# A change to a kernel

A Trainium2 kernel in Tile. Each change is traced through the code before it is run; then its result is given, and at the end why.

## The inputs

From the reference program:

~~~python
D_MODEL = 1024
BATCH = 1
SEQ = 512
DEPTH = 2
BLOCK = 128
HEAD_DIM = 64
N_HEADS_FOX = 16
N_HEADS_DIL = 16
WIDTH_FOX = N_HEADS_FOX * HEAD_DIM
WIDTH_DIL = N_HEADS_DIL * HEAD_DIM
DIL_PATTERNS = ((128, 1), (512, 4), (2048, 16))
N_HEADS_RET = 4
RET_QK_DIM = 256
RET_V_DIM = 512
RET_CHUNK = 128
ROT_BASE = 10000.0
EPS = 1e-6
NEG = -1e30
N_EVEN = (DEPTH + 1) // 2
N_ODD = DEPTH // 2
EVEN_IN = 4 * WIDTH_FOX + N_HEADS_FOX + 4 * WIDTH_DIL
EVEN_MIX = WIDTH_FOX + WIDTH_DIL
ODD_IN = 2 * N_HEADS_RET * RET_QK_DIM + 2 * N_HEADS_RET * RET_V_DIM
ODD_MIX = N_HEADS_RET * RET_V_DIM
kernel_name = "hybrid_fox_dilated_retention_trunk"
f32 = jnp.float32
_drawn_inputs = setup_inputs
def setup_inputs(seed: int = 0) -> dict:
    key = jax.random.key(seed)
    ks = jax.random.split(key, 12)
    x = jax.random.normal(ks[0], (BATCH, SEQ, D_MODEL), f32)
    even_norm = 1.0 + 0.02 * jax.random.normal(ks[1], (N_EVEN, D_MODEL), f32)
    even_w_in = jax.random.normal(ks[2], (N_EVEN, D_MODEL, EVEN_IN), f32) * D_MODEL ** -0.5
    even_b_f = jax.random.uniform(ks[3], (N_EVEN, N_HEADS_FOX), f32, 1.0, 5.0)
    even_w_out = jax.random.normal(ks[4], (N_EVEN, EVEN_MIX, D_MODEL), f32) * EVEN_MIX ** -0.5
    odd_norm = 1.0 + 0.02 * jax.random.normal(ks[5], (N_ODD, D_MODEL), f32)
    odd_w_in = jax.random.normal(ks[6], (N_ODD, D_MODEL, ODD_IN), f32) * D_MODEL ** -0.5
    odd_w_out = jax.random.normal(ks[7], (N_ODD, ODD_MIX, D_MODEL), f32) * ODD_MIX ** -0.5
    final_norm = 1.0 + 0.02 * jax.random.normal(ks[8], (D_MODEL,), f32)
    return {"x": x, "even_norm": even_norm, "even_w_in": even_w_in, "even_b_f": even_b_f,
            "even_w_out": even_w_out, "odd_norm": odd_norm, "odd_w_in": odd_w_in,
            "odd_w_out": odd_w_out, "final_norm": final_norm}
def setup_inputs(seed=0):
    import zlib
    import numpy as np
    out = dict(_drawn_inputs(seed))
    spreads = {}
    factors = {'even_norm': 6.559,
     'final_norm': 8.992,
     'odd_norm': 8.0,
     'odd_w_in': 2.768,
     'odd_w_out': 2.772}
    for name, (base, spread) in spreads.items():
        noise = np.random.default_rng([zlib.crc32(name.encode()), seed]).standard_normal(out[name].shape)
        drawn = base * np.exp(spread * noise) if base else spread * noise
        out[name] = __import__('jax').numpy.asarray(drawn.astype(out[name].dtype))
    for name, factor in factors.items():
        out[name] = (out[name] * factor).astype(out[name].dtype)
    return out
~~~

## The kernel

This version passes the check below. Parts that the changes do not touch are left out, as marked.

~~~python
from contextlib import ExitStack
import numpy as np
import concourse.bass as bass
from concourse import mybir
from concourse._compat import with_exitstack
F32 = mybir.dt.float32
F32R = mybir.dt.float32r
AF = mybir.ActivationFunctionType
ALU = mybir.AluOpType
PSUM = bass.MemoryType.PSUM
P = 128
S = 512
D = 1024
KT = D // P
NT = S // P
EPS = 1e-6
# ... lines 17 to 19 left out
MASKED = 1e30
OFF = (0, 128, 384, 768)
OFFT = (0, 512, 896, 1152)
TRI = 1280
def _tables():
    p = np.arange(P)[:, None]
    g = np.arange(S)[None, :]
    ident = np.eye(P, dtype=np.float32)
    d = p - g + 384
    mult = ((d >= 0) & (d <= 128)).astype(np.int64)
    mult += (d >= 0) & (d % 4 == 0)
    mult += (d >= 0) & (d % 16 == 0)
    dil = np.where(mult > 0, -np.log(np.maximum(mult, 1).astype(np.float64)), MASKED).astype(np.float32)
    causal = np.where(np.arange(P)[None, :] <= p, 0.0, MASKED).astype(np.float32)
    half = 128
    inv = (np.float32(1.0) / (np.float32(10000.0) ** np.linspace(0.0, 1.0, half, dtype=np.float32))).astype(np.float32)
# ... lines 36 to 49 stand in the diff
    keep = ctx.enter_context(tc.tile_pool(name="keep", bufs=1))
    wp = ctx.enter_context(tc.tile_pool(name="wp", bufs=3))
    sm = ctx.enter_context(tc.tile_pool(name="sm", bufs=4))
    pp = ctx.enter_context(tc.tile_pool(name="pp", bufs=3, space=PSUM))
    ps_s = ctx.enter_context(tc.tile_pool(name="ps_s", bufs=2, space=PSUM))
    ps_t = ctx.enter_context(tc.tile_pool(name="ps_t", bufs=2, space=PSUM))
    ps_o = ctx.enter_context(tc.tile_pool(name="ps_o", bufs=1, space=PSUM))
    def r32(ap):
        return ap.bitcast(F32)
    xres = keep.tile([P, NT, D], F32, name="xres")
    xT = keep.tile([P, 2, KT, S], F32R, name="xT")
    xsrc = x[0].rearrange("(t p) d -> p t d", p=P)
    ident = keep.tile([P, P], F32, name="ident")
    dma(out=ident, in_=ident_d)
    dma(out=xres[:, 0, :], in_=xsrc[:, 0, :])
# ... lines 65 to 67 left out
    def norm_gain(g_row, pool_, tag):
        g = pool_.tile([P, D], F32, tag=tag, name="gain")
        dma(out=g, in_=g_row.partition_broadcast(P))
        return g
    def rstd_of(v):
        sd = sm.tile([P, 1], F32, tag="sd", name="sd")
        act.activation(sd, v, AF.Sqrt)
        r = sm.tile([P, 1], F32, tag="rs", name="rs")
        dve.reciprocal(r, sd)
        e = sm.tile([P, 1], F32, tag="re", name="re")
        dve.scalar_tensor_tensor(e, r, v, r, ALU.mult, ALU.mult)
        dve.tensor_scalar(e, e, -0.5, 1.5, ALU.mult, ALU.add)
        dve.tensor_tensor(r, r, e, ALU.mult)
        return r
    def row_scale(t, junk):
# ... lines 83 to 85 left out
        dve.tensor_scalar(v, ss, 1.0 / D, EPS, ALU.mult, ALU.add)
        return rstd_of(v)
    H = D // 2
    def half_stats(st, t, c, junk):
        ss = sm.tile([P, 1], F32, tag="ss", name="ss")
        act.activation(junk, xres[:, t, c * H:(c + 1) * H], AF.Square, accum_out=ss)
        v = sm.tile([P, 1], F32, tag="var", name="var")
        dve.tensor_scalar(v, ss, 1.0 / D, st["v"] if c else EPS, ALU.mult, ALU.add)
        st["v"] = v
        if c:
            st["r"] = rstd_of(v)
    def rms(t, gain, dst):
        dve.scalar_tensor_tensor(dst, xres[:, t, :], row_scale(t, dst), gain, ALU.mult, ALU.mult)
    def split(hi, lo, src, scale=1.0):
        act.activation(hi, src, AF.Copy, scale=scale)
        if scale == 1.0:
            dve.tensor_tensor(lo, src, r32(hi), ALU.subtract)
        else:
            dve.scalar_tensor_tensor(lo, src, scale, r32(hi), ALU.mult, ALU.subtract)
    def transpose_tile(t, xn):
        for q in range(2):
            ps = ps_t.tile([P, 4, P], F32, tag="t", name="ps_xt")
            for k in range(4):
                kt = 4 * q + k
# ... lines 110 to 129 stand in the diff
                l4 = l.rearrange("p k (two f) -> p k two f", two=2)
# ... lines 131 to 152 stand in the diff
                h, l = weights()
                for b in range(2):
                    for k in range(4):
                        kt = kc * 4 + k
                        cs = slice(b * P, (b + 1) * P)
                        three(ps[b], h[:, k, cs], l[:, k, cs], xT[:, 0, kt, :], xT[:, 1, kt, :],
                              kt == 0, kt == KT - 1)
                        if kt == KT - 1:
                            done(b, ps[b])
# ... lines 162 to 168 stand in the diff
            for o in range(NT if by_tile else 2):
                if not by_tile:
                    ws.append(weights())
                for i in range(2 if by_tile else NT):
                    t, kc = (o, i) if by_tile else (i, o)
                    h, l = ws[kc]
                    for k in range(4):
                        kt = kc * 4 + k
                        ts_ = slice(t * P, (t + 1) * P)
                        three(ps[t // 2][:, t % 2, :], xT[:, 0, kt, ts_], xT[:, 1, kt, ts_], h[:, k, :], l[:, k, :],
                              kt == 0 and t % 2 == 0, kt == KT - 1 and t % 2 == 1)
                        if kt == KT - 1 and t % 2 == 1:
                            done(t // 2, ps[t // 2])
                        yield 1.5 * MM
# ... lines 183 to 189 stand in the diff
            for k in range(nk):
                h, l = ws[k // 2]
                yh, yl = y(k // 2)
                ts_ = slice(t * P, (t + 1) * P)
                three(ps, yh[:, k % 2, ts_], yl[:, k % 2, ts_], h[:, k % 2, :], l[:, k % 2, :], k == 0, k == nk - 1)
                if k == nk - 1:
                    xr = xres[:, t, cq * 512:(cq + 1) * 512]
                    dve.tensor_tensor(xr, ps, xr, ALU.add)
                    if by_tile:
                        by_tile(t, cq)
                yield 3 * MM
        def work():
            if by_tile is None:
                for cq in range(2):
                    ws = [weights() for _ in range(nc_)]
                    for t in range(NT):
                        yield from one(t, cq, ws)
            else:
                ws = [[weights() for _ in range(nc_)] for cq in range(2)]
                for t in range(NT):
# ... lines 210 to 215 stand in the diff
        flow = (c for f in fillers for c in f[1])
        for i, step in enumerate(steps):
            step()
            share = upto[i] if upto else (i + 1) / n
            while spent < total * share - 0.3:
                c = next(flow, None)
                if c is None:
                    break
                spent += c
        for _ in flow:
            pass
    win, win1 = even_w_in[0], odd_w_in[0]
# ... lines 228 to 245 stand in the diff
        qp = l0.enter_context(tc.tile_pool(name="qp", bufs=5))
        gp = l0.enter_context(tc.tile_pool(name="gp", bufs=2))
        ap_ = l0.enter_context(tc.tile_pool(name="ap", bufs=4))
        dil = cst.tile([P, S], F32, name="dil")
        causal = cst.tile([P, P], F32, name="causal")
        bf = cst.tile([32, 1], F32, name="bf")
        pool.memset(bf, 0.0)
        def load_constants():
            dma(out=dil, in_=dil_d)
            dma(out=causal, in_=causal_d)
            dma(out=bf[0:16, :], in_=even_b_f.rearrange("o h -> h o"))
        c_th = cst.tile([P, NT, 16], F32, name="c_th")
        c_dram = l0.enter_context(tc.tile_pool(name="cdram", bufs=1, space=bass.MemoryType.DRAM)).tile(
            [16, S], F32, name="c_dram")
        def forget_gates():
            c_hs = ap_.tile([16, S], F32, tag="bias", name="c_hs", bufs=3)
            raw = cst.tile([P, KT, 16], F32, name="fw")
            dma(out=raw, in_=win[:, 4096:4112].rearrange("(k p) c -> p k c", p=P))
            hl = cst.tile([P, KT, 32], F32R, name="fwhl")
            split(hl[:, :, 0:16], hl[:, :, 16:32], raw)
            pf = pp.tile([P, S], F32, tag="p", name="pfa")
            for kt in range(KT):
                pe.matmul(pf[0:32, :], lhsT=hl[:, kt, :], rhs=xT[:, 0, kt, :], start=kt == 0, stop=False)
                pe.matmul(pf[0:16, :], lhsT=hl[:, kt, 0:16], rhs=xT[:, 1, kt, :], start=False, stop=kt == KT - 1)
            z = ap_.tile([32, S], F32, tag="cs", name="fz", bufs=2)
            act.activation(z, pf[0:32, :], AF.Identity, bias=bf, scale=1.0)
            zt = ps_t.tile([P, NT, 32], F32, tag="t", name="ps_zt")
            for t in range(NT):
                pe.transpose(zt[:, t, :], z[:, t * P:(t + 1) * P], ident[0:32, 0:32])
            def tl(n):
                return sm.tile([P, NT * 16], F32, tag="fgate", name=n, bufs=6)
            zz = tl("f_z")
            zz3 = zz.rearrange("p (t h) -> p t h", t=NT)
            dve.tensor_copy(zz3, zt[:, :, 16:32])
            dve.tensor_tensor(zz3, zt[:, :, 0:16], zz3, ALU.add)
            nz = tl("f_nz")
            dve.tensor_scalar(nz, zz, -1.0, None, ALU.mult)
# ... lines 283 to 308 left out
            zero = ap_.tile([16, S], F32, tag="cs", name="zero16", bufs=2)
# ... lines 310 to 316 left out
        def evac_k(store):
            def done(b, ps):
                ka = qp.tile([P, S], F32R, tag="k", name="ka", bufs=6)
                kb = qp.tile([P, S], F32R, tag="k", name="kb", bufs=6)
                kl = qp.tile([P, S], F32R, tag="kl", name="kl", bufs=1)
                split(ka, kl, ps)
                dma(out=r32(kb[64:128, :]), in_=r32(kl[64:128, :]))
                dma(out=r32(kb[0:64, :]), in_=r32(ka[64:128, :]))
                dma(out=r32(ka[64:128, :]), in_=r32(kl[0:64, :]))
                store.extend([ka, kb])
            return done
        def evac_q(store):
            def done(b, ps):
                qa = qp.tile([P, 2, S], F32R, tag="q", name="qa")
                qb = qp.tile([P, 2, S], F32R, tag="q", name="qb")
                split(qa[:, 0, :], qa[:, 1, :], ps, scale=-0.125)
                dma(out=r32(qb[64:128, :, :]), in_=r32(qa[64:128, :, :]))
                dma(out=r32(qb[0:64, 0, :]), in_=r32(qa[64:128, 1, :]))
                dma(out=r32(qb[0:64, 1, :]), in_=r32(qa[64:128, 0, :]))
                dma(out=r32(qa[64:128, 0, :]), in_=r32(qa[0:64, 1, :]))
                dma(out=r32(qa[64:128, 1, :]), in_=r32(qa[0:64, 0, :]))
                store.extend([qa, qb])
            return done
        def evac_v(store):
            def done(b, ps):
                if b == 0:
                    store.append(gp.tile([P, NT, 4, P], F32R, tag="v", name="v"))
                src = ps.rearrange("p t (h d) -> p t h d", d=64)
                vv = store[0][:, 2 * b:2 * b + 2]
                split(vv[:, :, 0::2, 0:64], vv[:, :, 0::2, 64:128], src[:, :, 0::2, :])
                split(vv[:, :, 1::2, 64:128], vv[:, :, 1::2, 0:64], src[:, :, 1::2, :])
            return done
        def evac_gate(store):
            def done(b, ps):
                if b == 0:
                    store.append(gp.tile([P, 2, S], F32, tag="gate", name="gate"))
                dve.tensor_copy(store[0][:, b, :], ps)
                if b == 1:
                    act.activation(store[0], store[0], AF.Silu)
            return done
        def softmax_block(hs, i):
# ... lines 358 to 363 left out
            st = sm.tile([P, 3], F32, tag="st", name="st", bufs=8)
# ... lines 365 to 371 left out
        def transpose_block(hs, j):
# ... lines 373 to 376 left out
            th = ap_.tile([P, n], F32R, tag=f"pth{j}", name="pth", bufs=1)
# ... lines 378 to 380 left out
        def pv_block(hs, j):
# ... lines 382 to 385 left out
            th, tl = hs["pt"][j]
            pe.matmul(po[:, j * P:S], lhsT=v, rhs=th[:, 0:n], start=(j == 0), stop=False)
            pe.matmul(po[:, j * P:S], lhsT=v, rhs=tl[:, 0:n], start=False, stop=(j == NT - 1))
        def finish_head(hs):
            g, (pair, e), po = hs["g"], divmod(hs["hd"], 2), hs["o"]
            if e == 0:
                g["y"] = ap_.tile([P, S], F32, tag="y", name="y", bufs=1)
                g["tmp"] = ap_.tile([P, S], F32, tag="tmp", name="tmp", bufs=1)
# ... lines 394 to 396 left out
            y, tmp = g["y"], g["tmp"]
# ... lines 398 to 401 left out
                pool.tensor_tensor(y, y, g["gate"][0][:, pair, :], ALU.mult)
                split(g["yh"][:, pair, :], g["yl"][:, pair, :], y)
        def fox_bias(head):
            made = {}
            def make(i):
                if "cs" not in made:
                    made["cs"] = ap_.tile([P, S], F32, tag="cs", name="cs", bufs=2)
# ... lines 409 to 411 left out
                pool.tensor_scalar(row[:, 0:n], made["cs"][:, 0:n], 1.0, c_th[:, i, head:head + 1],
                                   ALU.mult, ALU.add)
# ... lines 414 to 419 left out
        for kind in ORDER:
            j = sum(g["kind"] == kind for g in G)
            if kind == "D":
                base, bias, h0, r0 = [4112 + 1024 * i + 256 * j for i in range(4)], dil_bias, 0, 1024 + 256 * j
            else:
                base, bias, h0, r0 = [1024 * i + 256 * j for i in range(4)], fox_bias, 4 * j, 256 * j
            g = dict(kind=kind, q=[], k=[], v=[], gate=[], r0=r0, heads=[])
            cq, ck, cv, cg = base
            g["proj"] = [proj_tokens(win, cv, evac_v(g["v"]), by_tile=not G),
                         proj_features(win, ck, evac_k(g["k"])), proj_features(win, cq, evac_q(g["q"]))]
            g["gproj"] = proj_features(win, cg, evac_gate(g["gate"]))
            for hd in range(4):
                make, get = bias(h0 + hd)
                g["heads"].append(dict(g=g, hd=hd, make=make, bias=get, p={}, pt={}))
            G.append(g)
        heads = [h for g in G for h in g["heads"]]
        def gates():
            forget_gates()
            yield 6.0
        def last_tile(t, c):
            if t == 0 and c == 0:
                late["gain1"] = norm_gain(odd_norm[0], qp, "q")
            if c == 0:
                late["xn"] = qp.tile([P, D], F32, tag="q", name="xn")
            xn = late["xn"]
            half_stats(late, t, c, ap_.tile([P, H], F32, tag="cs", name="junk", bufs=2))
            hs = slice(c * H, (c + 1) * H)
            pool.tensor_tensor(xn[:, hs], xres[:, t, hs], late["gain1"][:, hs], ALU.mult)
            if c:
                for h in range(2):
                    hs = slice(h * H, (h + 1) * H)
                    act.activation(xn[:, hs], xn[:, hs], AF.Copy, scale=late["r"])
                transpose_tile(t, xn)
        def out_of(*js, by_tile=None):
            return out_proj(lambda i: (G[js[i]]["yh"], G[js[i]]["yl"]), even_w_out[0], [G[j]["r0"] for j in js], by_tile)
        outs = {n: out_of(*js) for n, js in OUTS.items()}
        last_out = out_of(7, by_tile=last_tile)
        order = []
        for n in range(8):
            f = []
            if n == ORDER.index("F") - 1:
                f.append(([], gates(), 6.0))
            nxt = G[n + 1]["proj"] if n < 7 else []
            f.append(G[n]["gproj"])
            f += nxt[:1]
            f += [outs[n]] if n in outs else []
# ... lines 466 to 473 stand in the diff
                if ahead < 4 * len(heads):
                    heads[ahead // 4]["make"](3 - ahead % 4)
                if hn < len(heads):
                    hs = heads[hn]
                    hs["q"], hs["k"] = hs["g"]["q"][hs["hd"]], hs["g"]["k"][hs["hd"]]
                    hs["v"] = hs["g"]["v"][0]
                    softmax_block(hs, 3 - k)
                if 0 <= hn - 1 < len(heads):
                    transpose_block(heads[hn - 1], k)
                    if k:
                        pv_block(heads[hn - 1], k - 1)
                if k == 0 and hn >= 2:
                    pv_block(heads[hn - 2], 3)
                    finish_head(heads[hn - 2])
            return go
        warm = pp.tile([P, P], F32, tag="p", name="warm")
        for _ in range(WARM):
# ... lines 491 to 499 stand in the diff
            xn = [qp.tile([P, D], F32, tag="q", name="xn") for _ in range(NT)]
            def begin(t):
                r = row_scale(t, wp.tile([P, D], F32, tag="wl", name="junk"))
                pool.tensor_tensor(xn[t], xres[:, t, :], gain0, ALU.mult)
                return r
            rms(0, gain0, xn[0])
            for t in range(1, NT):
                r = begin(t)
                if t == 1:
                    split_next()
                dve.tensor_scalar(xn[t], xn[t], r, None, ALU.mult)
                transpose_tile(t - 1, xn[t - 1])
                if t == 2:
                    split_next()
            transpose_tile(NT - 1, xn[NT - 1])
        for f in G[0]["proj"]:
            for _ in f[1]:
                pass
        for n in range(8):
            steps = [step(hn, k) for hn in range(4 * n, 4 * n + 4) for k in range(4)]
            if n == 7:
                steps += [step(32, k) for k in range(4)] + [step(33, 0)]
            interleave(steps, order[n])
        for _ in last_out[1]:
# ... lines 524 to 571 stand in the diff
            if j == 0:
                r["a"] = (hp.tile([P, TRI], F32R, tag="ah", name="ah"), hp.tile([P, TRI], F32R, tag="al", name="al"))
            ps = ps_s.tile([P, S], F32, tag="s", name="ps_a")
# ... lines 575 to 583 stand in the diff
            for j in range(i + 1):
                c = OFFT[j] + (i - j) * P
                three(po, ah[:, c:c + P], al[:, c:c + P], vh[:, j, :], vl[:, j, :], j == 0, j == i)
            stt = sm.tile([P, 6], F32, tag="bn", name="bn")
            dve.bn_stats(stt, po)
# ... lines 589 to 598 stand in the diff
                r["y"] = (hp.tile([P, 4, S], F32R, tag="y1h", name="y1h"), hp.tile([P, 4, S], F32R, tag="y1l", name="y1l"))
            pt = ps_t.tile([P, 4, P], F32, tag="t", name="ps_yt")
            for k in range(4):
                pe.transpose(pt[:, k, :], r["yn", i][:, k * P:(k + 1) * P], ident)
            split(r["y"][0][:, :, i * P:(i + 1) * P], r["y"][1][:, :, i * P:(i + 1) * P], pt)
        def steps_of(r, f):
            return [lambda fn=fn, i=i: fn(r, i) for fn, i in f]
# ... lines 606 to 621 stand in the diff
                pool.tensor_tensor(xg, xres[:, t, 0:H], gain[:, 0:H], ALU.mult)
                return
            act.activation(o[:, 0:H], xg, AF.Copy, scale=late["r"])
# ... lines 625 to 640 stand in the diff
            pass
_INS = ['x', 'even_norm', 'even_w_in', 'even_b_f', 'even_w_out', 'odd_norm', 'odd_w_in', 'odd_w_out', 'final_norm']
_OUTS = [((1, 512, 1024), 'float32')]
def kernel(**inputs):
    import numpy as _np
    import concourse.bacc as _bacc
    import concourse.tile as _tile
    from concourse import mybir as _mybir
    from concourse.bass_utils import run_bass_kernel_spmd as _run
    nc = _bacc.Bacc("TRN2", target_bir_lowering=False, num_devices=1)
    arrays, args = {}, []
    named = [(name, _np.ascontiguousarray(inputs[name])) for name in _INS] + list(_tables().items())
    for name, a in named:
        arrays[f"in_{name}_dram"] = a
        args.append(nc.dram_tensor(f"in_{name}_dram", a.shape, _mybir.dt.from_np(a.dtype), kind="ExternalInput").ap())
    for i, (shape, dtype) in enumerate(_OUTS):
        dt = _mybir.dt.from_np(_np.dtype(dtype))
        args.append(nc.dram_tensor(f"out_{i}_dram", shape, dt, kind="ExternalOutput").ap())
# ... lines 659 to 664 left out
~~~

## The check

Each version is built for the chip and then run in the instruction-level simulator with its race detector on. The run must end, and the outputs must be finite and agree with the reference within bounds. A version can fail by a data race, a semaphore race, a deadlock, NaN or inf, wrong values, a read of memory that it has not written, or a refusal by the build. The simulator fills memory that was never written with NaN and refuses most reads of bytes that still belong to an earlier tile. Tile gives a tile its slot at its first write; tiles of one tag take their slots in the order in which the code first writes them, while other ready work may be reordered; a deadlock over slots is found when the kernel is built.

## Change 1, to the kernel above

~~~diff
--- before.py
+++ after.py
@@ -36,14 +36,15 @@
     ang = (np.arange(S, dtype=np.float32)[None, :] * inv[:, None]).astype(np.float32)
     rot = np.stack([np.cos(ang.astype(np.float64)), np.sin(ang.astype(np.float64))], axis=1).astype(np.float32)
     lg = np.log1p(-np.power(np.float32(2.0), np.float32(-5.0) - np.arange(4, dtype=np.float32))).astype(np.float32)
-    rel = (g - p).astype(np.float64)
-    dec = np.where(rel[:, None, :] >= 0,
-                   np.exp(lg.astype(np.float64)[None, :, None] * np.maximum(rel, 0.0)[:, None, :]),
-                   0.0) / 16.0
-    return {"ident": ident, "dil": dil, "causal": causal, "rot": rot, "dec": dec.astype(np.float32)}
+    pos = (np.arange(NT)[None, :] * P + p).astype(np.float64)
+    l64 = lg.astype(np.float64)[None, :, None]
+    ret = np.stack([np.exp(-l64 * pos[:, None, :]) / 16.0, EPS * np.exp(-2.0 * l64 * pos[:, None, :])], axis=1)
+    upper = (np.arange(P)[None, :] >= p).astype(np.float32)
+    return {"ident": ident, "dil": dil, "causal": causal, "rot": rot,
+            "ret": ret.reshape(P, 8 * NT).astype(np.float32), "upper": upper}
 @with_exitstack
 def trunk(ctx: ExitStack, tc, x, even_norm, even_w_in, even_b_f, even_w_out,
-          odd_norm, odd_w_in, odd_w_out, final_norm, ident_d, dil_d, causal_d, rot_d, dec_d, out):
+          odd_norm, odd_w_in, odd_w_out, final_norm, ident_d, dil_d, causal_d, rot_d, ret_d, upper_d, out):
     nc = tc.nc
     pe, act, dve, pool = nc.tensor, nc.scalar, nc.vector, nc.gpsimd
     dma = nc.sync.dma_start
@@ -110,20 +111,46 @@
                 pe.transpose(ps[:, k, :], xn[:, kt * P:(kt + 1) * P], ident)
             dst = xT[:, :, 4 * q:4 * q + 4, t * P:(t + 1) * P]
             split(dst[:, 0], dst[:, 1], ps)
-    plan, loaded, ready, late = [], [], [], {}
-    def load_next():
-        if plan:
-            src, de = plan.pop(0)
-            raw = wp.tile([P, src.shape[0] // P, src.shape[1]], F32, tag="raw", name="w_raw")
-            dma(out=raw, in_=src.rearrange("(k p) c -> p k c", p=P))
-            loaded.append((raw, de))
-    def split_next():
-        if loaded:
-            raw, de = loaded.pop(0)
-            shape = list(raw.shape)
-            wpool = late["wpool"] if de is None else wp
-            h = wpool.tile(shape, F32R, tag="wh", name="w_h")
-            l = wpool.tile(shape, F32R, tag="wl", name="w_l")
+    loads, ready, late = [], [], {}
+    todo = []
+    issued = [0]
+    LOOK = 2
+    def plain_split(raw, shape, de, tiles):
+        h, l = tiles(shape) if tiles else (wp.tile(shape, F32R, tag="wh", name="w_h"),
+                                           wp.tile(shape, F32R, tag="wl", name="w_l"))
+        if de:
+            r = raw.rearrange("p k (f two) -> p k two f", two=2)
+            h4 = h.rearrange("p k (two f) -> p k two f", two=2)
+            l4 = l.rearrange("p k (two f) -> p k two f", two=2)
+            for e in range(2):
+                split(h4[:, :, e], l4[:, :, e], r[:, :, e])
+        else:
+            n = shape[1] // 2
+            for i in range(2):
+                sl = slice(i * n, (i + 1) * n)
+                split(h[:, sl], l[:, sl], raw[:, sl])
+        return h, l
+    def add_chunks(chunks):
+        for c in chunks:
+            if c[0] == "quad":
+                add_quad(*c[1:])
+                continue
+            src, de, tiles = c
+            slot = {}
+            loads.append((src, slot, None))
+            shape = [P, src.shape[0] // P, src.shape[1]]
+            todo.append((len(loads), lambda slot=slot, shape=shape, de=de, tiles=tiles:
+                         plain_split(slot.pop("raw"), shape, de, tiles)))
+    def add_quad(q11, q12, q21, q22, de):
+        sl = [{} for _ in range(4)]
+        base = len(loads)
+        for q, t in ((q11, sl[0]), (q12, sl[1]), (q22, sl[3]), (q21, sl[2])):
+            loads.append((q, t, "quad"))
+        st = {}
+        sub = ALU.subtract
+        def sp(raw):
+            h = wp.tile([P, 4, 256], F32R, tag="wh", name="w_h")
+            l = wp.tile([P, 4, 256], F32R, tag="wl", name="w_l")
             if de:
                 r = raw.rearrange("p k (f two) -> p k two f", two=2)
                 h4 = h.rearrange("p k (two f) -> p k two f", two=2)
@@ -131,22 +158,58 @@
                 for e in range(2):
                     split(h4[:, :, e], l4[:, :, e], r[:, :, e])
             else:
-                n = shape[1] // 2
-                for i in range(2):
-                    sl = slice(i * n, (i + 1) * n)
-                    split(h[:, sl], l[:, sl], raw[:, sl])
-            ready.append((h, l))
-        load_next()
+                split(h, l, raw)
+            return h, l
+        def o_b11():
+            st["t1"] = sl[1]["raw"]
+            st["t3"] = wp.tile([P, 4, 256], F32, tag="raw", name="t3")
+            return sp(sl[0]["raw"])
+        def o_t1():
+            pool.tensor_tensor(st["t3"], sl[3]["raw"], st["t1"], sub)
+            pool.tensor_tensor(st["t1"], st["t1"], sl[0]["raw"], sub)
+            return sp(st["t1"])
+        def o_t2():
+            pool.tensor_tensor(st["t1"], sl[3]["raw"], st["t1"], sub)
+            return sp(st["t1"])
+        def o_t4():
+            pool.tensor_tensor(st["t1"], sl[2]["raw"], st["t1"], sub)
+            return sp(st["t1"])
+        todo.append((base + 1, o_b11))
+        todo.append((base + 3, o_t1))
+        todo.append((base + 3, o_t2))
+        todo.append((base + 3, lambda: sp(sl[3]["raw"])))
+        todo.append((base + 3, lambda: sp(st["t3"])))
+        todo.append((base + 4, lambda: sp(sl[2]["raw"])))
+        todo.append((base + 4, o_t4))
+    at = [0]
+    def load_upto(n):
+        while issued[0] < min(n, len(loads)):
+            src, slot, kind = loads[issued[0]]
+            issued[0] += 1
+            shape = [P, src.shape[0] // P, src.shape[1]]
+            if kind:
+                raw = late["quads"].tile(shape, F32, tag="raw4", name="w_raw")
+            else:
+                raw = wp.tile(shape, F32, tag="raw", name="w_raw")
+            dma(out=raw, in_=src.rearrange("(k p) c -> p k c", p=P))
+            slot["raw"] = raw
+    def split_next():
+        if at[0] < len(todo):
+            need, fn = todo[at[0]]
+            at[0] += 1
+            load_upto(need)
+            ready.append(fn())
+            load_upto(todo[min(at[0] + LOOK - 1, len(todo) - 1)][0])
     def weights():
         split_next()
         return ready.pop(0)
     MM = 0.216
-    def three(ps, ah, al, bh, bl, first, last):
-        pe.matmul(ps, lhsT=ah, rhs=bh, start=first, stop=False)
-        pe.matmul(ps, lhsT=ah, rhs=bl, start=False, stop=False)
-        pe.matmul(ps, lhsT=al, rhs=bh, start=False, stop=last)
+    def three(ps, ah, al, bh, bl, first, last, more=False):
+        pe.matmul(ps, lhsT=ah, rhs=bh, start=first, stop=False, skip_group_check=more)
+        pe.matmul(ps, lhsT=ah, rhs=bl, start=False, stop=False, skip_group_check=more)
+        pe.matmul(ps, lhsT=al, rhs=bh, start=False, stop=last, skip_group_check=more)
     def proj_features(w, c0, done, deinterleave=False):
-        chunks = [(w[kc * 512:(kc + 1) * 512, c0:c0 + 256], deinterleave) for kc in range(2)]
+        chunks = [(w[kc * 512:(kc + 1) * 512, c0:c0 + 256], deinterleave, None) for kc in range(2)]
         def work():
             ps = [pp.tile([P, S], F32, tag="p", name=f"pf{b}") for b in range(2)]
             for kc in range(2):
@@ -162,7 +225,7 @@
                         yield 3 * MM
         return chunks, work(), 48 * MM
     def proj_tokens(w, c0, done, by_tile=False):
-        chunks = [(w[kc * 512:(kc + 1) * 512, c0:c0 + 256], False) for kc in range(2)]
+        chunks = [(w[kc * 512:(kc + 1) * 512, c0:c0 + 256], False, None) for kc in range(2)]
         def work():
             ps = [pp.tile([P, 2, 256], F32, tag="p", name=f"pt{b}") for b in range(2)]
             ws = [weights() for _ in range(2)] if by_tile else []
@@ -183,7 +246,8 @@
         return chunks, work(), 48 * MM
     def out_proj(y, w, rows, by_tile=None):
         nc_, nk = len(rows), 2 * len(rows)
-        chunks = [(w[r:r + 256, cq * 512:(cq + 1) * 512], None if by_tile and nc_ * cq + i > 2 else False)
+        chunks = [(w[r:r + 256, cq * 512:(cq + 1) * 512], False,
+                   (lambda shape: late["own"](shape)) if by_tile and nc_ * cq + i > 2 else None)
                   for cq in range(2) for i, r in enumerate(rows)]
         def one(t, cq, ws):
             ps = pp.tile([P, 512], F32, tag="p", name="po")
@@ -210,6 +274,59 @@
                     for cq in range(2):
                         yield from one(t, cq, ws[cq])
         return chunks, work(), 24 * nk * MM
+    def proj_quad(w, cols, done, features=False, deinterleave=False):
+        q = [[w[kc * 512:(kc + 1) * 512, c:c + 256] for c in cols] for kc in range(2)]
+        chunks = [("quad", q[0][0], q[0][1], q[1][0], q[1][1], deinterleave)]
+        def x_op(name, hl, kt, o):
+            if name == "S3":
+                a, t0 = xT[:, hl, kt, :], 1
+            elif name[0] == "S":
+                a, t0 = late["xS"][:, "124".index(name[1]), hl, kt, :], 0
+                return a if o is None else a[:, o * P:(o + 1) * P]
+            else:
+                a, t0 = xT[:, hl, 4 * (int(name[2]) - 1) + kt, :], int(name[1]) - 1
+            a = a.rearrange("p (t c) -> p t c", c=P)[:, t0::2, :]
+            return a if o is None else a[:, o, :]
+        def product(ps, name, start, stop):
+            h, l = weights()
+            for o in range(2):
+                for kt in range(4):
+                    f, g = start and o == 0 and kt == 0, stop and o == 1 and kt == 3
+                    if features:
+                        os_ = slice(o * P, (o + 1) * P)
+                        dst = ps[:, o, :].rearrange("p (t c) -> p t c", c=P)
+                        if name in ("S1", "S2", "S4"):
+                            dst = ps[:, o, :]
+                        three(dst, h[:, kt, os_], l[:, kt, os_],
+                              x_op(name, 0, kt, None), x_op(name, 1, kt, None), f, g, not start)
+                    else:
+                        three(ps[:, o, :], x_op(name, 0, kt, o), x_op(name, 1, kt, o), h[:, kt, :], l[:, kt, :],
+                              f, g, not start)
+                    yield 1.5 * MM
+        def work():
+            def region(name):
+                return pp.tile([P, 2, 256], F32, tag="p", name=name)
+            def kept(ps, name):
+                c = late["t2k"](name)
+                act.activation(c, ps, AF.Copy)
+                return c
+            X, Y = region("qx"), region("qy")
+            yield from product(X, "A11", True, True)
+            p1 = kept(X, "p1")
+            yield from product(Y, "S1", True, True)
+            p5 = kept(Y, "p5")
+            yield from product(X, "S2", False, True)
+            u2 = kept(X, "u2")
+            yield from product(Y, "S4", False, True)
+            done(0, 1, Y, u2)
+            yield from product(X, "S3", False, True)
+            done(1, 1, X, p5)
+            Z = region("qz")
+            yield from product(Z, "A12", True, True)
+            done(0, 0, Z, p1)
+            yield from product(X, "A22", False, True)
+            done(1, 0, X, None)
+        return chunks, work(), 84 * MM
     def interleave(steps, fillers, upto=None):
         total = sum(f[2] for f in fillers)
         spent, n = 0.0, len(steps)
@@ -228,18 +345,24 @@
     R = []
     for hd in range(4):
         r = dict(hd=hd)
-        qk = [proj_features(win1, c0 + 256 * hd, lambda b, ps, r=r, n=n: late["rotate"](r, n)(b, ps), True)
-              for n, c0 in (("k", 1024), ("q", 0))]
-        v, g = ([proj_tokens(win1, c0 + 512 * hd + 256 * c, lambda b, ps, r=r, n=n, c=c: late[n](r, c)(b, ps),
-                             by_tile=hd == 0 and n == "v" and c == 0)
-                 for c in range(2)] for n, c0 in (("v", 2048), ("g", 4096)))
-        r["proj"] = v + g + qk if hd == 0 else qk + g + v
+        kq = proj_quad(win1, (1024 + 256 * hd, 256 * hd),
+                       lambda th, ch, a, b, r=r: late["rotate"](r, th, ch, a, b), True, True)
+        v0 = 2048 + 512 * hd
+        if hd == 0:
+            v = [proj_tokens(win1, v0 + 256 * c, lambda b, ps, r=r, c=c: late["v"](r, c)(b, ps), by_tile=c == 0)
+                 for c in range(2)]
+        else:
+            v = [proj_quad(win1, (v0, v0 + 256), lambda th, ch, a, b, r=r: late["vq"](r, th, ch, a, b))]
+        g0 = 4096 + 512 * hd
+        r["g"] = proj_quad(win1, (g0, g0 + 256), lambda th, ch, a, b, r=r: late["g"](r, th, ch, a, b))
+        r["proj"] = v + [kq] if hd == 0 else [kq] + v
         r["out"] = out_proj(lambda i, r=r: [z[:, 2 * i:2 * i + 2] for z in r["y"]], odd_w_out[0],
                             [512 * hd, 512 * hd + 256],
                             by_tile=(lambda t, c: late["final"](t, c)) if hd == 3 else None)
         R.append(r)
-    fillers1 = R[0]["proj"] + [f for n in range(4) for f in (([R[n - 1]["out"]] if n else [])
-                                                             + (R[n + 1]["proj"] if n < 3 else []))] + [R[3]["out"]]
+    fill1 = [[R[n]["g"]] + ([R[n - 1]["out"]] if n else [])
+             + (R[n + 1]["proj"] if n < 3 else []) for n in range(4)]
+    fillers1 = R[0]["proj"] + [f for fs in fill1 for f in fs] + [R[3]["out"]]
     plan1 = [c for f in fillers1 for c in f[0]]
     with ExitStack() as l0:
         cst = l0.enter_context(tc.tile_pool(name="cst0", bufs=1))
@@ -466,8 +589,8 @@
             f += nxt[1:]
             order.append(f)
         for f in G[0]["proj"] + [f for fs in order for f in fs] + [last_out]:
-            plan.extend(f[0])
-        plan.extend(plan1)
+            add_chunks(f[0])
+        add_chunks(plan1)
         def step(hn, k):
             def go():
                 ahead = 4 * hn + k + 2
@@ -491,9 +614,9 @@
             pe.matmul(warm, lhsT=ident, rhs=ident, start=True, stop=True)
         gain0 = norm_gain(even_norm[0], qp, "q")
         dma(out=xres[:, 1, :], in_=xsrc[:, 1, :])
-        load_next()
+        load_upto(1)
         dma(out=xres[:, 2, :], in_=xsrc[:, 2, :])
-        load_next()
+        load_upto(2)
         dma(out=xres[:, 3, :], in_=xsrc[:, 3, :])
         load_constants()
         with tc.manual_schedule(engines={mybir.EngineType.Activation, mybir.EngineType.DVE}):
@@ -524,48 +647,100 @@
             pass
     with ExitStack() as l1:
         cst = l1.enter_context(tc.tile_pool(name="cst1", bufs=1))
+        quads = l1.enter_context(tc.tile_pool(name="quads", bufs=4))
         hp = l1.enter_context(tc.tile_pool(name="hp", bufs=1))
-        ap1 = l1.enter_context(tc.tile_pool(name="ap1", bufs=2))
+        ap1 = l1.enter_context(tc.tile_pool(name="ap1", bufs=5))
+        late["quads"] = quads
         rot = cst.tile([P, 2, S], F32, name="rot")
         dma(out=rot, in_=rot_d)
-        cos, sin = rot[:, 0, :], rot[:, 1, :]
-        dec = cst.tile([P, 4, S], F32, name="dec")
-        dma(out=dec, in_=dec_d)
-        def rotate_done(r, which):
-            def done(b, ps):
-                if b == 0:
-                    r["t"] = [ap1.tile([P, S], F32, tag=f"rt{i}", name=f"rt{i}", bufs=1) for i in range(4)]
-                    dve.tensor_tensor(r["t"][0], ps, cos, ALU.mult)
-                    dve.tensor_tensor(r["t"][2], ps, sin, ALU.mult)
-                    return
-                t = r["t"]
-                hi = hp.tile([P, 2, S], F32R, tag=which + "h", name=which + "h")
-                lo = hp.tile([P, 2, S], F32R, tag=which + "l", name=which + "l")
-                dve.tensor_tensor(t[1], ps, sin, ALU.mult)
-                dve.tensor_tensor(t[3], ps, cos, ALU.mult)
-                pool.tensor_tensor(t[0], t[0], t[1], ALU.subtract)
-                pool.tensor_tensor(t[2], t[2], t[3], ALU.add)
-                split(hi[:, 0, :], lo[:, 0, :], t[0])
-                split(hi[:, 1, :], lo[:, 1, :], t[2])
-                r[which] = hi, lo
-            return done
+        ret = cst.tile([P, 2, 4, NT], F32, name="ret")
+        dma(out=ret, in_=ret_d.rearrange("p (a h t) -> p a h t", a=2, h=4))
+        upper = cst.tile([P, P], F32, name="upper")
+        dma(out=upper, in_=upper_d)
+        xS = cst.tile([P, 3, 2, 4, 256], F32R, name="xS")
+        late["xS"] = xS
+        def t2k(name):
+            return ap1.tile([P, 2, 256], F32, tag="t", name=name)
+        late["t2k"] = t2k
+        def x_sums():
+            def quarter(hl, kc, th):
+                a = xT[:, hl, 4 * kc:4 * kc + 4, :]
+                return a.rearrange("p k (t c) -> p k t c", c=P)[:, :, th::2, :]
+            def whole(kc, th, i, eng):
+                f = tmp[kc][th][i]
+                eng.tensor_tensor(f, r32(quarter(0, kc, th)[:, :, i, :]), r32(quarter(1, kc, th)[:, :, i, :]), ALU.add)
+                return f
+            big = [hp.tile([P, 4, 4, P], F32, tag=f"y1{n}", name="xf") for n in "hl"]
+            tmp = [[[big[i][:, 2 * kc + th] for i in range(2)] for th in range(2)] for kc in range(2)]
+            sub = ALU.subtract
+            for i in range(2):
+                a21, a22 = whole(0, 1, i, dve), whole(1, 1, i, pool)
+                a11, a12 = whole(0, 0, i, pool), whole(1, 0, i, pool)
+                cs = slice(i * P, (i + 1) * P)
+                dve.tensor_tensor(a22, a21, a22, ALU.add)
+                split(xS[:, 0, 0, :, cs], xS[:, 0, 1, :, cs], a22)
+                dve.tensor_tensor(a22, a22, a11, sub)
+                split(xS[:, 1, 0, :, cs], xS[:, 1, 1, :, cs], a22)
+                dve.tensor_tensor(a12, a12, a22, sub)
+                split(xS[:, 2, 0, :, cs], xS[:, 2, 1, :, cs], a12)
+                pool.tensor_tensor(a21, a11, a21, sub)
+                late["s3", i] = a21
+        def x_s3():
+            for i in range(2):
+                a = xT.rearrange("p a k (t c) -> p a k t c", c=P)[:, :, 0:4, 2 * i + 1, :]
+                split(a[:, 0], a[:, 1], late["s3", i])
+        def rotate_done(r, th, ch, a, b):
+            which = "kq"[ch]
+            if which not in r:
+                r[which] = (hp.tile([P, 2, S], F32R, tag=which + "h", name=which + "h"),
+                            hp.tile([P, 2, S], F32R, tag=which + "l", name=which + "l"))
+            if b is None:
+                src, tc_ = a, t2k("rc")
+            else:
+                src = tc_ = b
+                dve.tensor_tensor(b, a, b, ALU.add)
+            ts_ = t2k("rs")
+            def table(n):
+                t = rot[:, n, :].rearrange("p (t c) -> p t c", c=P)[:, th::2, :]
+                return t.unsqueeze(1).to_broadcast([P, 2, 2, P])
+            c4, tc4, ts4 = (z.rearrange("p e (t c) -> p e t c", c=P) for z in (src, tc_, ts_))
+            dve.tensor_tensor(ts4, c4, table(1), ALU.mult)
+            dve.tensor_tensor(tc4, c4, table(0), ALU.mult)
+            pool.tensor_tensor(tc_[:, 0], tc_[:, 0], ts_[:, 1], ALU.subtract)
+            pool.tensor_tensor(tc_[:, 1], ts_[:, 0], tc_[:, 1], ALU.add)
+            hi, lo = (z.rearrange("p e (t c) -> p e t c", c=P)[:, :, th::2, :] for z in r[which])
+            split(hi, lo, tc4)
+        def v_tiles(r):
+            if "v" not in r:
+                r["v"] = (hp.tile([P, NT, S], F32R, tag="vh", name="vh"),
+                          hp.tile([P, NT, S], F32R, tag="vl", name="vl"))
+            return r["v"]
         def v_done(r, c):
             def done(b, ps):
-                if b == 0 and c == 0:
-                    r["v"] = (hp.tile([P, NT, S], F32R, tag="vh", name="vh"),
-                              hp.tile([P, NT, S], F32R, tag="vl", name="vl"))
                 cs = slice(256 * c, 256 * (c + 1))
-                split(r["v"][0][:, 2 * b:2 * b + 2, cs], r["v"][1][:, 2 * b:2 * b + 2, cs], ps)
+                vh, vl = v_tiles(r)
+                split(vh[:, 2 * b:2 * b + 2, cs], vl[:, 2 * b:2 * b + 2, cs], ps)
             return done
-        def g_done(r, c):
-            def done(b, ps):
-                if b == 0 and c == 0:
-                    r["g"] = hp.tile([P, NT, S], F32, tag="gate1", name="gate1", bufs=2)
-                cs = slice(256 * c, 256 * (c + 1))
-                dve.tensor_copy(r["g"][:, 2 * b:2 * b + 2, cs], ps)
-                if b == 1 and c == 1:
-                    act.activation(r["g"], r["g"], AF.Silu)
-            return done
+        def vq_done(r, th, ch, a, b):
+            vh, vl = v_tiles(r)
+            c = a
+            if b is not None:
+                c = b
+                dve.tensor_tensor(b, a, b, ALU.add)
+            cs = slice(256 * ch, 256 * (ch + 1))
+            split(vh[:, th::2, cs], vl[:, th::2, cs], c)
+        def g_done(r, th, ch, a, b):
+            if "gate" not in r:
+                r["gate"], r["gn"] = hp.tile([P, NT, S], F32, tag="gate1", name="gate1"), 0
+            g = r["gate"]
+            gq = g[:, th::2, 256 * ch:256 * (ch + 1)]
+            if b is None:
+                act.activation(gq, a, AF.Copy)
+            else:
+                dve.tensor_tensor(gq, a, b, ALU.add)
+            r["gn"] += 1
+            if r["gn"] == 4:
+                act.activation(g, g, AF.Silu)
         def scores(r, j):
             n = S - P * j
             (kh, kl), (qh, ql) = r["k"], r["q"]
@@ -575,9 +750,10 @@
             for e in range(2):
                 three(ps[:, 0:n], kh[:, e, j * P:(j + 1) * P], kl[:, e, j * P:(j + 1) * P],
                       qh[:, e, j * P:S], ql[:, e, j * P:S], e == 0, e == 1)
-            a = ap1.tile([P, S], F32, tag="a", name="a")
-            dve.tensor_tensor(a[:, 0:n], ps[:, 0:n], dec[:, r["hd"], 0:n], ALU.mult)
-            split(r["a"][0][:, OFFT[j]:OFFT[j] + n], r["a"][1][:, OFFT[j]:OFFT[j] + n], a[:, 0:n])
+            hi, lo = (z[:, OFFT[j]:OFFT[j] + n] for z in r["a"])
+            split(hi, lo, ps[:, 0:n], scale=ret[:, 0, r["hd"], j:j + 1])
+            for z in (hi, lo):
+                pool.tensor_tensor(z[:, 0:P], r32(z[:, 0:P]), upper, ALU.mult)
         def retain(r, i):
             (ah, al), (vh, vl) = r["a"], r["v"]
             po = ps_o.tile([P, S], F32, tag="o", name="ps_r")
@@ -589,10 +765,10 @@
             mv = sm.tile([P, 2], F32, tag="mv", name="mv")
             dve.bn_aggr(mv, stt)
             v = sm.tile([P, 1], F32, tag="var", name="var1")
-            dve.tensor_scalar(v, mv[:, 1:2], EPS, None, ALU.add)
-            yn = ap1.tile([P, S], F32, tag="yn", name="yn")
+            dve.tensor_tensor(v, mv[:, 1:2], ret[:, 1, r["hd"], i:i + 1], ALU.add)
+            yn = t2k("yn").rearrange("p a b -> p (a b)")
             dve.tensor_scalar(yn, po, mv[:, 0:1], rstd_of(v), ALU.subtract, ALU.mult)
-            pool.tensor_tensor(yn, yn, r["g"][:, i, :], ALU.mult)
+            pool.tensor_tensor(yn, yn, r["gate"][:, i, :], ALU.mult)
             r["yn", i] = yn
         def y_block(r, i):
             if i == 0:
@@ -606,16 +782,23 @@
         UPTO = (.06, .12, .18, .24, .30, .36, .42, .48, .55, .62, .68, .74)
         SCORES = [(scores, j) for j in range(NT)]
         REST = [(retain, 0), (retain, 1), (y_block, 0), (retain, 2), (y_block, 1), (retain, 3), (y_block, 2), (y_block, 3)]
-        late.update(wpool=l1.enter_context(tc.tile_pool(name="wlast", bufs=1)), rotate=rotate_done, v=v_done, g=g_done)
-        for f in R[0]["proj"]:
-            for _ in f[1]:
-                pass
+        late.update(own=lambda shape: (hp.tile(shape, F32R, tag="qh", name="w_h"), hp.tile(shape, F32R, tag="ql", name="w_l")),
+                    rotate=rotate_done, v=v_done, vq=vq_done, g=g_done)
+        (first, second, kq0) = R[0]["proj"]
+        for _ in first[1]:
+            pass
+        x_sums()
+        for _ in second[1]:
+            pass
+        x_s3()
+        for _ in kq0[1]:
+            pass
         dst = out[0].rearrange("(t p) d -> p t d", p=P)
         def final(t, c):
             gain = late["gain"]
             if c == 0:
                 late["o"] = wp.tile([P, D], F32, tag="raw", name="o")
-                late["xg"] = ap1.tile([P, H], F32, tag="a", name="xg")
+                late["xg"] = t2k("xg").rearrange("p a b -> p (a b)")
             o, xg = late["o"], late["xg"]
             half_stats(late, t, c, o[:, c * H:(c + 1) * H])
             if c == 0:
@@ -625,16 +808,16 @@
             dve.scalar_tensor_tensor(o[:, H:D], xres[:, t, H:D], late["r"], gain[:, H:D], ALU.mult, ALU.mult)
             for h in range(2):
                 dma(out=dst[:, t, h * H:(h + 1) * H], in_=o[:, h * H:(h + 1) * H])
-        late["gain"] = norm_gain(final_norm, hp, "gain")
         late["final"] = final
         for n in range(3):
-            fill = ([R[n - 1]["out"]] if n else []) + R[n + 1]["proj"]
-            interleave(steps_of(R[n], SCORES + REST), fill, UPTO)
+            interleave(steps_of(R[n], SCORES + REST), fill1[n], UPTO)
         tiles = R[3]["out"][1]
         def out_tile(r, t):
             for _ in range(8):
                 next(tiles)
-        interleave(steps_of(R[3], SCORES + [(retain, i) for i in range(NT)]), [R[2]["out"]])
+        def gain_in(r, i):
+            late["gain"] = norm_gain(final_norm, hp, "kh")
+        interleave(steps_of(R[3], SCORES + [(gain_in, 0)] + [(retain, i) for i in range(NT)]), fill1[3])
         for fn in steps_of(R[3], [(y_block, 0), (y_block, 1), (out_tile, 0), (y_block, 2), (out_tile, 1), (y_block, 3)]):
             fn()
         for _ in tiles:
~~~

### Trace

1. Hunks in order.
- Tables: `dec` is replaced by `ret` [P, 32] and `upper` [P, P].
- Loader: `plan`/`loaded` become `loads`/`todo`; `add_quad` is added, with four `raw4` tiles and a `t3` in tag `raw`.
- `three` gains `more`; the projection chunks become triples.
- `proj_quad` is new: three `pp` banks of tag `p`, and copies from `t2k`.
- The list `R`: k and q, v and gate become quads. Gate leaves `R[0]["proj"]` and goes into `fill1[n]`.
- Layer 0 calls: `add_chunks`, `load_upto`.
- Layer 1 pools: `quads` bufs=4, `ap1` bufs=5 of one tag `t`, `xS`, and `gate1` now with one slot.
- `scores` and `retain` use `ret`, `upper` and `r["gate"]`; the tail takes tags `qh`, `ql` and `kh`.

2. Is the seven-product scheme right? `o_t1` makes t3 = B22−B12 and t1 = B12−B11. `o_t2` makes B22−T1. `o_t4` makes B21−T2. The todo order is B11, T1, T2, B22, T3, B21, B21−T2. The products run A11, S1, S2, S4, S3, A12, A22, so each takes its own weight. X holds P1, then +S2T2 = U2, then +S3T3, then +A22(B21−T2). Y holds S1T1 + S4B22. `done(0, 1, Y, u2)` gives C12, `done(1, 1, X, p5)` gives C22, `done(0, 0, Z, p1)` gives C11, and `done(1, 0, X, None)` gives C21. In `x_sums`, S1 = A21+A22, S2 = S1−A11, S4 = A12−S2 and S3 = A11−A21. The algebra agrees.

3. PSUM flags: a region [P, 2, 256] in fp32 is 2 KiB, one bank. `f = start and o == 0 and kt == 0` puts one start on the bank. The o=1 half finds its bits clear and overwrites, then adds, and later products with start=False add. The Trainium skill's PSUM page states exactly this clearing and adding rule. The ScalarE copy in `kept` does not touch the bits. This part is consistent.

4. Does a quad load reach `late["quads"]` before layer 1 sets it? `R[0]["proj"]` begins with two `proj_tokens`, four plain chunks. At the last layer 0 split the lookahead reaches `todo[at + 1]`, the second of these. No quad is loaded in layer 0.

5. Does `x_s3` destroy an input? It writes kt 0..3 at token tiles 1 and 3, which is A21. It runs after both `proj_tokens` passes and after `x_sums` read that quarter. The products afterwards use A11, A12, A22 and S3, never A21. The xf tiles under tags `y1h`/`y1l` are read last by `x_s3`, before the first `y_block`.

6. New operands: `split(..., scale=ret[...])` passes a [P, 1] scalar to an activation and to `scalar_tensor_tensor`, and the skill's ScalarE and VectorE pages allow pointer scalars. The `upper` product is on GpSimd with SBUF operands only. `o_t1` likewise uses SBUF raw tiles.

7. Space in layer 1, per partition in bytes. The printed `keep` tiles take 49664, `wp` 36864, `cst1` 29312, `quads` 16384, `ap1` 10240. `hp` takes k/q 16384, v 16384, gate 8192, y 16384, a 10240, together 67584. The sum is 210048. `sm` with 32-byte slots comes to about 2688, giving 212736 against about 212,800. It is close; lines left out may hold more, so no refusal can be read off the printed lines.

8. Slots of tag `t`: p1, p5 and u2 may be live beside two `yn`. The fourth kind, `rs`, then waits for `yn`, whose last reader is the PE transpose of `y_block`. That transpose does not depend on `rs`, and ready work may pass. No cycle is visible.

9. Who writes `r["gate"]` before `retain` reads it? The reader is `pool.tensor_tensor(yn, yn, r["gate"][:, i, :], ALU.mult)`. Formerly the gate belonged to `R[0]["proj"]` and was finished before the first interleave. Now the three consumed there are `(first, second, kq0)`, with no gate. The gate of R[0] is `fill1[0][0]`, run only as filler during R[0]'s own steps.

10. Trip n=0 by hand. `fill1[0]` is g 84 MM + kq 84 + v 84 = 252 MM = 54.432. Steps 0..3 are `scores`, step 4 is `(retain, 0)`. `interleave` calls `step()` first and then fills to `upto[i]`, so before step 4 the share is UPTO[3] = .24. The bound is 54.432·.24 − 0.3 = 12.76. Each yield adds 1.5·0.216 = 0.324; after 39 yields spent is 12.636, after 40 it is 12.96, and the loop stops. A product has 2·4 = 8 yields, so 40 yields is exactly five products. The `done(1, 1, ...)` after the fifth runs only on the next resume.

11. Thus only `done(0, 1, Y, u2)` has run when `retain(0)` is issued. In `g_done` that wrote `g[:, 0::2, 256:512]`, with gn = 1. `retain(0)` reads `gate[:, 0, 0:512]`. Columns 0:256 of tile 0 are written by `done(0, 0, Z, p1)`, after the sixth product, which is later in the program. The dictionary key exists, so the trace raises no Python error, and the tile has its slot. Tile tracks dependencies on earlier accesses, so the later write is ordered behind this read, not before it. Half the operand is unwritten on every schedule.

12. Later trips: n=1 has total 348 MM = 75.168; the bound is 17.74, so 55 yields have run. `done(0, 0)` has run but `done(1, 0)` has not, so the `AF.Silu` under `if r["gn"] == 4` comes after `retain(0)`: the values there would be wrong. n=2 has the same total. For R[3], `fill1[3]` (g 84 + out 96) over nine equal steps reaches about 5/9 of 180, near 99 MM after `gain_in`, so the gate is complete.

13. Weighing: the read in step 11 is certain and comes first, in the first head of layer 1. The missing Silu of step 12 is met later. The unwritten bytes are either NaN fill or leftovers of a layer 0 tile; both are a read of memory this tile never had written. The forecast is a failure by an unwritten read of `gate1`.

Verdict before the run: it reads memory that it has not written, or goes out of bounds (chance of passing: 4 in 100).

### Result

The version read memory that it had not written, or went out of bounds.

~~~text
RuntimeError: Attempt to read data for sbuf tensor gate1_7510 (id: 1150) accessed memory that's potentially conflicting with
  - pi_6283 (line 488, id: 998)
  - pi_6368 (line 488, id: 1010)
~~~

## Trying a fix

Steps 10 to 12 found this. The refused read of gate1_7510 (id 1150) is the first head's gate in retain, only partly written. pi_6283 (id 998) and pi_6368 (id 1010), both at line 488, are likely layer 0 softmax tiles whose old bytes lie there.

~~~diff
--- before.py
+++ after.py
@@ -780,5 +780,5 @@
         def steps_of(r, f):
             return [lambda fn=fn, i=i: fn(r, i) for fn, i in f]
-        UPTO = (.06, .12, .18, .24, .30, .36, .42, .48, .55, .62, .68, .74)
+        UPTO = (.09, .18, .27, .36, .45, .53, .55, .57, .59, .62, .68, .74)
         SCORES = [(scores, j) for j in range(NT)]
         REST = [(retain, 0), (retain, 1), (y_block, 0), (retain, 2), (y_block, 1), (retain, 3), (y_block, 2), (y_block, 3)]
~~~

Before retain(0) the bound is now 19.30 for n=0 and 26.76 for n=1 and 2, above the gate's 18.144, so the last done and Silu are issued first. At .53 the previous out, ending at 38.88, is under 39.54 and precedes y_block(0), sparing the one y1h slot. The next v still comes after all steps. Slots of tag t, the SBUF total and the seven-product rounding remain risks. Chance of passing: 77 in 100.

The patched version passed the check.

The run tried all the changed entries together. By the count, the fourth, .36, is the one that puts gate and Silu before `(retain, 0)`. It was not run on a chip. No run shows that the .53 is needed. "The next v still comes after all steps" is wrong at n=0: .68 gives 36.71 against 36.288, so its first two yields come before `(y_block, 3)`; its writes to the v tiles come after all steps. Line 488's tiles were a guess at left-out lines.

## Why change 1 failed

For most reads, every byte of a tile that is read must be written, in program order, before the read; the rule comes from the code and the message, since Tile orders a read only behind writes already traced. Before the change each gate was finished before its head's steps began, so `UPTO` never had to cover it. By the code, a chip would multiply by stale bytes too (not run).

The trace in hindsight. Steps 10 and 11 decided it, and their counts hold. Step 1 is false in "v and gate become quads": head 0's v stays two `proj_tokens`, as step 4 itself uses. Step 4 miscounts: the two `split_next()` calls under `t == 1` and `t == 2` keep the splitting two chunks ahead, so the last lookahead in layer 0 reaches the fourth plain chunk, not the second; its conclusion that no quad is loaded there still holds. Step 12's second fault recounts: for n=1 the limit of 17.74 gives 55 of 56 yields, so the Silu is late. The patched version lacks it: 75.168·.36 − 0.3 = 26.76. The trace left out that `(retain, 1)` at n=0 has 50 yields, so tile 1's columns 0:256 are unwritten too; there the patched limit is 54.432·.45 − 0.3 = 24.19. `R[3]` needed no mending: its even shares give 38.88·5/9 − 0.3 = 21.3 before `(retain, 0)`. The result settles step 13's doubt: leftover bytes, not NaN fill. That the failing version was built and reached a read in the simulator settles steps 7 and 8.

To carry over. When a producer moves into the filler of the same steps that consume it, recount yields up to each consuming step, including the resume that runs the last `done`, against the share table.
